# A change to a kernel

A Trainium2 kernel in raw Bass. Each change is traced through the code before it is run; then its result is given, and at the end why.

## The inputs

From the reference program:

~~~python
D_MODEL = 1024
BATCH = 1
SEQ = 512
DEPTH = 1
GRID_W = 64
CTX_LEN = 256
EPS = 1e-6
N_MOD = 6
SSD_EXPAND = 2
D_SSD = SSD_EXPAND * D_MODEL
SSD_HEADDIM = 64
SSD_HEADS = D_SSD // SSD_HEADDIM
SSD_GROUPS = 4
SSD_HPG = SSD_HEADS // SSD_GROUPS
SSD_STATE = 128
SSD_CONV = 3
SSD_CHUNK = 128
D_BC = SSD_GROUPS * SSD_STATE
D_XBC = D_SSD + 2 * D_BC
DT_MIN = 1e-3
DT_MAX = 1e-1
ATT_HEADS = 16
ATT_KV_HEADS = 4
ATT_GROUP = ATT_HEADS // ATT_KV_HEADS
ATT_HEADDIM = 64
WINDOW = 128
ATT_BLOCK = 128
D_Q = ATT_HEADS * ATT_HEADDIM
D_KV = ATT_KV_HEADS * ATT_HEADDIM
ROPE_BASE = 10000.0
D_FF = 2816
FFN_CONV = 3
N_BRANCH = 2
Z0 = 0
XBC0 = Z0 + D_SSD
DT0 = XBC0 + D_XBC
Q0 = DT0 + 2 * SSD_HEADS
K0 = Q0 + D_Q
V0 = K0 + D_KV
G0 = V0 + D_KV
D_IN = G0 + N_BRANCH * D_MODEL
CHUNK = 64
MEM_LEN = 256
NEG = -1e30
FOX_HEAD_DIM = 64
D_FOX = 3 * D_MODEL // 4
FOX_HEADS = D_FOX // FOX_HEAD_DIM
Q_BLOCK = 128
D_S5 = 3 * D_MODEL // 4
S5_GROUP = 16
S5_GROUPS = D_S5 // S5_GROUP
def setup_inputs(seed=0):
    out = dict(first_inputs(seed))
    for name, value in second_inputs(seed + 1).items():
        if name != "x":
            out[name + "_2"] = value
    return out
def setup_inputs(seed=0):
    import zlib
    import numpy as np
    out = dict(_drawn_inputs(seed))
    spreads = {}
    factors = {'ctx': 3.76,
     'b_mod': 5.101,
     'norm1_g': 4.253,
     'norm2_g': 3.496,
     'ssd_conv_b': 8.0,
     'ssd_d': 51.156,
     'ssd_norm_g': 6.457,
     'att_sink': 8.0,
     'ffn_conv_b': 8.0,
     'g_norm_2': 8.0,
     'g_mem_norm_2': 8.0,
     'g_final_2': 8.349,
     'b_merge_2': 41.701,
     'lam_re_2': 64.0,
     'lam_im_2': 64.0,
     'log_step_2': 62.712,
     's5_b_re_2': 64.0,
     's5_b_im_2': 64.0,
     's5_c_re_2': 64.0,
     's5_c_im_2': 64.0,
     'b_glu_2': 64.0}
    for name, (base, spread) in spreads.items():
        noise = np.random.default_rng([zlib.crc32(name.encode()), seed]).standard_normal(out[name].shape)
        drawn = base * np.exp(spread * noise) if base else spread * noise
        out[name] = __import__('jax').numpy.asarray(drawn.astype(out[name].dtype))
    for name, factor in factors.items():
        out[name] = (out[name] * factor).astype(out[name].dtype)
    return out
~~~

## The kernel

This version passes the check below. Parts that the changes do not touch are left out, as marked.

~~~python
from contextlib import ExitStack
import numpy as np
import concourse.bass as bass
from concourse import mybir
ALU = mybir.AluOpType
ACT = mybir.ActivationFunctionType
F32 = mybir.dt.float32
F32R = mybir.dt.float32r
BF16 = mybir.dt.bfloat16
AXX = mybir.AxisListType.X
P = 128
EPS = 1e-6
L = 512
# ... lines 14 to 36 left out
    def wait_ge(self, points):
        for name, v in points:
            if self.seen.get(name, 0) < v:
                self.seen[name] = v
                self.e.wait_ge(self.sems[name], v)
    def here(self):
        return [self.recent]
class Signal:
    def __init__(self, table, sems, sem, name, engine=None, by=1):
        sems[name] = sem
        self.table, self.sem, self.name, self.engine, self.by, self.n = table, sem, name, engine, by, 0
    def mark(self, *events):
        self.n += self.by
        if self.engine is not None:
            self.engine.recent = (self.name, self.n)
        for k in events:
            self.table.points.setdefault(k, []).append((self.name, self.n))
        return self.sem, self.by
    def so_far(self):
        return [(self.name, self.n)]
class Ring:
    def __init__(self, table, name, slots):
        self.table, self.name, self.slots, self.i = table, name, slots, 0
        self.users = [None] * len(slots)
    def take(self, use):
        k = self.i % len(self.slots)
        self.i += 1
        before, self.users[k] = self.users[k], use
        self.table.slots[self.name, use] = self.slots[k]
        return self.slots[k], before
# ... lines 67 to 73 left out
def merge(*tasks):
    whole = [sum(c for c, _ in t) for t in tasks]
    at, done, out = [0] * len(tasks), [0.0] * len(tasks), []
    while any(a < len(t) for a, t in zip(at, tasks)):
        _, i = min((done[i], i) for i, t in enumerate(tasks) if at[i] < len(t))
        cost, steps = tasks[i][at[i]]
        out += steps
        done[i] += cost / whole[i]
        at[i] += 1
    return out
CHUNKS = {0: [4, 5, 0, 1, 2], 1: [5, 4, 3, 2, 1]}
def ssd_steps(g):
    t = [(1.5, [("xt", g, 4), ("xt", g, 5)])]
    t.append((3.0, [("xt", g, c) for c in range(4)]))
    t.append((1.0, [("bt", g)]))
# ... lines 89 to 102 stand in the diff
            lead = []
        else:
            t.append((1.0, [("keep", g, c)]))
    return t
def xbc_steps(g):
    out, tail = [], []
    for i in range(6):
        out.append((8.5 if i < 5 else 5.5, tail + [("xbc", g, i)]))
        tail = [("conv", g, i)]
    return out + [(0.0, tail)]
# ... lines 113 to 129 left out
def window_steps():
    def shape(i):
# ... lines 132 to 189 left out
def powers_ops():
    ops = [("a", "first", 0)] + [("a", "double", k) for k in (1, 2, 4)] + [("a", "turn", 0)]
    ops += [("z8", "phase", i) for i in range(3)]
    for tab in ("z8", "q8"):
        ops.append((tab, "first", 0))
# ... lines 195 to 197 left out
N_POW = len(powers_ops())
def order():
    o = [("init",), ("norm1",)]
# ... lines 201 to 207 stand in the diff
    o += [("a2",)] + sum((s for _, s in z_steps(3)), []) + [("yrms",), ("fence", "ssd"), ("rope",)]
    o += [("q", 8), ("q", 9), ("kswap",)] + [("q", m) for m in range(8)]
    o += merge(window_steps(), gate_steps())
# ... lines 211 to 271 left out
    w, m, kt, _, _ = g
# ... lines 273 to 287 left out
        for _, _, split in self.blocks:
# ... lines 289 to 296 left out
def program(nc, A, out, plan, before):
    ctx = ExitStack()
    with ctx:
        table, sems = Table(), {}
        def signal(name, engine=None, by=1):
            return Signal(table, sems, ctx.enter_context(nc.semaphore(name)), name, engine, by)
        def at(*event):
            return before.points[event] if before else []
        def slot(ring, use):
            return before.slots[ring, use] if before else 0
        def take(engine, ring, use):
            k, user = ring.take(use)
            if user is not None:
                engine.wait_ge(at("free", ring.name, user))
            return k
        PE, ACTE, DVE, POOL, SP = (Engine(e, sems, n) for e, n in (
            (nc.tensor, "PE"), (nc.scalar, "ACT"), (nc.vector, "DVE"), (nc.gpsimd, "POOL"), (nc.sync, "SP")))
        FOUR = (PE, ACTE, DVE, POOL)
        gemm_done, mod_done, sums_done, turned = (signal(n, PE) for n in ("gemm_done", "mod_done", "sums_done", "turned"))
        ssd_done, scores_done, mixed, s5_done = (signal(n, PE) for n in ("ssd_done", "scores_done", "mixed", "s5_done"))
        w_high, x_high, a_moved, a_func, a_step = (signal(n, ACTE) for n in ("w_high", "x_high", "a_moved", "a_func", "a_step"))
# ... lines 318 to 324 stand in the diff
                                       "spill_out", "s5_in", "x_back", "o_out", "k_out", "k_in", "y5_in"))
        u_out = [signal(f"u_out{i}", by=16) for i in range(2)]
        y5_out = [signal(f"y5_out{i}", by=16) for i in range(2)]
        u_in = [signal(f"u_in{i}", by=16) for i in range(3)]
        def sbuf(name, shape, kb, dt=F32):
            return nc.alloc_sbuf_tensor_at(name, shape, dt, offset=384 + int(kb * 1024))
        cursor = [40 * 1024]
        def small(name, shape, dt=F32):
            n = int(np.prod(shape[1:])) * (2 if dt == BF16 else 4)
# ... lines 334 to 354 left out
        def C(name):
# ... lines 356 to 371 left out
        CTs = [sbuf(f"CTs{i}", [P, L], 117 + 13 * i) for i in (0, 1)]
        xsc_ = sbuf("xsc_", [P, 4, LC], 132)
        xtok = sbuf("xtok", [P, 6, 512], 136)
        Btok = sbuf("Btok", [P, 6, 128], 148)
# ... lines 376 to 387 stand in the diff
        csm, wdec, etot = sbuf("csm", [P, 6, 64], 219), sbuf("wdec", [P, 6, 64], 220.5), sbuf("etot", [P, 6, 64], 222)
        csd = A["csd"]
        kT = sbuf("kT", [P, 2, LT], 106)
# ... lines 391 to 475 left out
        def bank(use, ring, wide=1):
# ... lines 477 to 483 left out
            table.slots["bank", use] = b
            return b
        def bank_of(use):
            return slot("bank", use)
        def heads(x):
            return x.rearrange("p (r q) -> p r q", q=64)
# ... lines 490 to 495 stand in the diff
            n = i // 4
            lo, hi = max(n - 1, 0), min(n + 1, 3)
            nw = hi - lo + 1
            return n, i % 4, lo, hi, nw, 512 - nw * 128, nw * 128 + 256
        sq_ring = Ring(table, "sq", [0, 1])
        sq1_ring = Ring(table, "sq1", [0, 1])
        sqm_ring = Ring(table, "sqm", [0, 1])
# ... lines 503 to 512 left out
        def tensor_program():
# ... lines 514 to 576 left out
            for s in plan.order:
# ... lines 578 to 592 left out
                elif k == "dt":
# ... lines 594 to 601 left out
                    elif s[1] == 2:
                        b5, b6, b7 = (bank(("cum", i), (b,)) for i, b in enumerate((5, 6, 7)))
                        PE.wait_ge(at("log decay"))
                        e.matmul(wide6(b5)[:, :, 0:32], C("trif"), la[:, :, 0:32], start=True, stop=True)
                        e.matmul(wide6(b6)[:, :, 32:64], C("trib"), la[:, :, 32:64], start=True, stop=True)
                        e.matmul(wide6(b7), ones, la[:, :, :], start=True, stop=True).then_inc(*ssd_done.mark(("cumulated",)))
                    else:
                        b = bank("csturn", (3,))
                        PE.wait_ge(at("step weights"))
                        for c in range(4):
                            last = e.transpose(ps[0:64, b, c * 128:c * 128 + 128], csm[:, c, :], ident)
                        last.then_inc(*turned.mark(("sums turned",)))
# ... lines 614 to 637 left out
                elif k == "cb":
# ... lines 639 to 641 left out
                    for c in range(4):
                        t = slice(c * 128, (c + 1) * 128)
                        last = e.matmul(ps[:, b, t], BTs[g % 2][:, t], CTs[g % 2][:, t], start=True, stop=True)
                    last.then_inc(*ssd_done.mark(("cb", g)))
                elif k == "out":
                    _, g, c = s
                    b = bank(s, (5,))
                    PE.wait_ge(at("E", g, c))
                    for d in (0, 1):
                        PE.wait_ge(at("C scaled", g, c, d))
                        PE.wait_ge(at("entering", g, d, c))
# ... lines 653 to 661 stand in the diff
                elif k == "yrms":
                    rms("y")
                elif k == "rms":
# ... lines 665 to 682 left out
                elif k == "q":
# ... lines 684 to 689 left out
                    e.matmul(ps[:, b, :], C("perm"), x, start=True, stop=True).then_inc(*scores_done.mark(("permuted", m)))
# ... lines 691 to 815 left out
                elif k == "mpt":
# ... lines 817 to 821 left out
                    last.then_inc(*turned.mark(("mp turned", h, kb), *[("mP read", h)] * (kb == 1)))
# ... lines 823 to 835 left out
        def scalar_program():
# ... lines 837 to 847 left out
            def square(n, k, x, ring, buf, T):
                i = take(ACTE, ring, (n, k))
                e.activation(buf[:, i, 0:T], x, ACT.Square).then_inc(*a_func.mark(("square", n, k)))
            def root(n):
                _, r, tmp, T, _ = NORM[n]
                for t0 in range(0, T, L):
                    t1 = min(t0 + L, T)
                    ACTE.wait_ge(at("mean square", n, t0))
                    e.activation(tmp[:, 0, t0:t1], r[:, t0:t1], ACT.Sqrt).then_inc(*a_func.mark(("root", n, t0)))
            def high_part(x, k, src, *made):
                ACTE.wait_ge(list(made))
                dst = PAIR[x][0](k)
                e.copy(as_time(dst) if len(src.shape) == 3 else dst, src).then_inc(*x_high.mark(("high part", x, k)))
            def softplus(n, x, u, w, o):
                ACTE.wait_ge(at("abs", n))
                e.activation(u, u, ACT.Exp, scale=-1.0).then_inc(*a_func.mark(("exp abs", n)))
                ACTE.wait_ge(at("one plus", n))
# ... lines 865 to 876 stand in the diff
                last = e.activation(dst, S, ACT.Exp, bias=sm[:, 1:2], scale=scale, accum_out=sm[:, 2:3])
                if sink is None:
                    last.then_inc(*a_func.mark(event, drained))
                else:
                    last.then_inc(*a_func.mark(drained))
                    e.activation(sm[:, 3:4], sink, ACT.Exp, bias=sm[:, 1:2]).then_inc(*a_func.mark(event))
            for t, s in enumerate(plan.order):
                k = s[0]
                split_high(plan.upto[t])
                if k == "init":
                    ACTE.wait_ge(at("constants"))
                    e.activation(tmp16[:, :], V("c", 0, 16), ACT.Tanh, scale=0.5).then_inc(*a_func.mark(("tanh c",)))
# ... lines 889 to 897 left out
                elif k == "dt":
# ... lines 899 to 903 left out
                    elif s[1] == 1:
                        e.activation(rows[:, 64:128], rows[:, 64:128], ACT.Exp).then_inc(*a_func.mark(("a",)))
                        softplus("dt", flat(dt_), flat(csm), flat(wdec), flat(etot))
                    elif s[1] == 2:
                        ACTE.wait_ge(at("to end"))
                        e.activation(etot[:, :, :], wide6(bank_of(("cum", 2))), ACT.Exp).then_inc(
                            *a_func.mark(("chunk decay",), ("out of", ("cum", 2))))
                        ACTE.wait_ge(at("to end clamped"))
# ... lines 912 to 918 stand in the diff
                    m, cols = gemm_of(src)[1], gemm_of(src)[4]
                    for t0, t1 in cols:
                        key = (g, i, t0 > 0)
                        dst = (xsl[g % 2][:, i, :] if t0 == 0 else xsc_[:, i, :]) if i < 4 else BTs[g % 2][:, t0:t1] if i == 4 else CTs[g % 2][:, :]
                        ACTE.wait_ge(at("gemm", src, t0))
                        if g >= 2:
                            ACTE.wait_ge(at("group read", g - 2))
# ... lines 926 to 928 left out
                        taps(("x",) + key, ps[:, bank_of((src, t0)), 0:t1 - t0], t1 - t0, m, CW, dst)
                        j = take(ACTE, sq_ring, ("conv",) + key)
                        ACTE.wait_ge(at("taps", "x", *key))
# ... lines 932 to 940 stand in the diff
                            ACTE.wait_ge(at("y", g - 1, 3))
                        e.copy(xtok[:, c, :], ps[:, bank_of(s), :]).then_inc(*a_moved.mark(("x turned out", g, c), ("out of", s)))
                elif k == "bt":
                    g = s[1]
                    for c0, c1 in ((0, 4), (4, 6)):
                        ACTE.wait_ge(at("b turned", g, c0))
                        if g:
                            ACTE.wait_ge(at("y", g - 1, 3))
                        e.copy(Btok[:, c0:c1, :].rearrange("p a b -> p (a b)"), ps[:, bank_of(("bt", g, c0)), 0:(c1 - c0) * 128]).then_inc(
# ... lines 950 to 967 stand in the diff
                    i = take(ACTE, sq_ring, s)
                    ACTE.wait_ge(at("gemm", src, 0))
                    e.activation(sq[:, i, :], ps[:, bank_of((src, 0)), :], ACT.Tanh, scale=0.5).then_inc(*a_func.mark(("tanh z", m)))
                    ACTE.wait_ge(at("y gated", m))
                    e.activation(sq[:, i, :], yg[:, j, :], ACT.Square).then_inc(*a_func.mark(("y squared", m)))
                    e.activation(yg[:, j, :], yg[:, j, :], ACT.Copy, scale=V("sg", m)).then_inc(*a_step.mark())
                    ACTE.wait_ge(ACTE.here())
                    e.dma_start(A["ysc"][:, m, :], yg[:, j, :]).then_inc(*y_out.mark(("y stored", m)))
                elif k == "tmout":
                    _, name, q, c = s
                    if name == "w_v":
                        ACTE.wait_ge(at("group read", 2))
# ... lines 980 to 983 left out
                elif k == "kout":
                    m = s[1]
                    ACTE.wait_ge(at("group read", 2))
# ... lines 987 to 994 left out
                elif k == "fence":
# ... lines 996 to 1002 left out
                    if s[1] == "ssd":
                        ACTE.wait_ge(at("y stored", 15))
# ... lines 1005 to 1227 left out
        def vector_program():
# ... lines 1229 to 1240 left out
            def after_last():
                DVE.wait_ge(DVE.here())
# ... lines 1243 to 1393 left out
            for t, s in enumerate(plan.order):
                k = s[0]
                split_low(plan.upto[t])
                if k == "init":
                    DVE.wait_ge(at("constants"))
                    e.tensor_copy(maskb[:, 0, :], ident).then_inc(*v_made.mark())
                    e.tensor_copy(maskb[:, 1:3, :].rearrange("p a b -> p (a b)"), cst[:, 512:768]).then_inc(*v_made.mark(("bf16 masks",)))
# ... lines 1401 to 1404 left out
                    e.tensor_scalar(cs_[:, :], cs_[:, :], 0.5, None, ALU.mult).then_inc(*v_made.mark(("silu c",)))
# ... lines 1406 to 1409 left out
                elif k == "norm1":
# ... lines 1411 to 1414 left out
                    for j in range(8):
                        e.tensor_tensor(xin[:, j, :], xin[:, j, :], rstd1[:, :], ALU.mult).then_inc(*v_made.mark(("x normed", j)))
                elif k == "mod":
                    m = s[1]
                    DVE.wait_ge(at("modulation", m))
                    e.tensor_tensor(modS[:, m:m + 1, :], ps[:, bank_of(s), 0:2].rearrange("p (m s) -> p m s", s=2),
                                    V("bmod", m).unsqueeze(2).to_broadcast([P, 1, 2]), ALU.add).then_inc(
                        *v_moved.mark(("out of", s), ("mod", m)))
                elif k == "h1":
# ... lines 1424 to 1430 left out
                    e.tensor_scalar(v[:, 0:L], xin[:, j, 0:L], A1[:, j, 0:1], modS[:, j, 0:1], ALU.mult, ALU.add).then_inc(*v_made.mark())
# ... lines 1432 to 1434 left out
                elif k == "dt":
                    if s[1] == 1:
                        DVE.wait_ge(at("dt turned"))
                        e.tensor_tensor(dt_[:, :, :], wide6(bank_of("dtok")), rows[:, 0:64].unsqueeze(1).to_broadcast([P, 6, 64]), ALU.add).then_inc(
# ... lines 1439 to 1442 left out
                        e.scalar_tensor_tensor(out=la[:, :, :], in0=dt_[:, :, :], scalar=-1.0,
                                               in1=rows[:, 64:128].unsqueeze(1).to_broadcast([P, 6, 64]), op0=ALU.mult, op1=ALU.mult).then_inc(
                            *v_step.mark(("log decay",)))
                    elif s[1] == 2:
                        DVE.wait_ge(at("cumulated"))
                        for i, h in ((0, slice(0, 32)), (1, slice(32, 64))):
                            e.tensor_copy(csm[:, :, h], wide6(bank_of(("cum", i)))[:, :, h]).then_inc(*v_moved.mark(("out of", ("cum", i))))
                        after_last()
                        e.tensor_tensor(wdec[:, :, :], wide6(bank_of(("cum", 2))), csm[:, :, :], ALU.subtract).then_inc(*v_step.mark(("to end",)))
                        after_last()
                        e.tensor_scalar(flat(wdec), flat(wdec), 0.0, None, ALU.min).then_inc(*v_step.mark(("to end clamped",)))
                        DVE.wait_ge(at("decay to end"))
                        e.tensor_tensor(wdec[:, :, :], wdec[:, :, :], dt_[:, :, :], ALU.mult).then_inc(*v_step.mark(("step weights",)))
# ... lines 1456 to 1461 stand in the diff
                    m, cols = gemm_of(src)[1], gemm_of(src)[4]
                    for t0, t1 in cols:
                        key = (g, i, t0 > 0)
                        dst = (xsl[g % 2][:, i, :] if t0 == 0 else xsc_[:, i, :]) if i < 4 else BTs[g % 2][:, t0:t1] if i == 4 else CTs[g % 2][:, :]
                        taps(("x",) + key, ps[:, bank_of((src, t0)), 0:t1 - t0], t1 - t0, m, CW, dst, ("out of", (src, t0)))
                        th = sq[:, slot("sq", ("conv",) + key), 0:t1 - t0]
                        DVE.wait_ge(at("tanh", "x", *key))
                        e.scalar_tensor_tensor(out=dst, in0=th, scalar=1.0, in1=dst, op0=ALU.add, op1=ALU.mult).then_inc(
                            *v_made.mark(("x",) + key, ("free", "sq", ("conv",) + key)))
                elif k == "xt":
                    _, g, c = s
                    if c % 2:
# ... lines 1474 to 1476 left out
                        e.tensor_copy(xtok[:, c, :], ps[:, bank_of(s), :]).then_inc(*v_moved.mark(("x turned out", g, c), ("out of", s)))
                elif k == "state":
# ... lines 1479 to 1481 left out
                    if n == 0:
                        DVE.wait_ge(at("sums stored"))
                        DVE.wait_ge(at("state", g, d, n))
                        e.tensor_copy(dst, ps[:, bank_of(s), :]).then_inc(*v_moved.mark(("out of", s)))
                    else:
                        c, h0 = CHUNKS[d][n], d * 32 + g * 8
                        last = st0[:, :] if n == 1 else st[:, d, use - 1 if d == 0 else use + 1, :]
                        DVE.wait_ge(at("chunk decay"))
                        DVE.wait_ge(at("out of", ("state", g, d, n - 1)))
                        e.tensor_tensor(heads(stt_[:, :]), heads(last), head_scale(etot[:, c, h0:h0 + 8]), ALU.mult).then_inc(*v_step.mark())
# ... lines 1492 to 1495 left out
                        e.tensor_tensor(dst, stt_[:, :], ps[:, bank_of(s), :], ALU.add).then_inc(
                            *v_moved.mark(("entering", g, d, use), ("out of", s)))
                elif k == "cbm":
# ... lines 1499 to 1534 stand in the diff
                        DVE.wait_ge(at("y stored", 4 * g - 1))
                    DVE.wait_ge(at("y", g, c))
                    for j in range(4):
                        e.scalar_tensor_tensor(out=yg[:, j, c * 128:(c + 1) * 128], in0=xsl[g % 2][:, j, c * 128:(c + 1) * 128],
                                               scalar=V("dsk", 4 * g + j), in1=ps[:, bank_of(("out", g, c)), j * 128:(j + 1) * 128],
                                               op0=ALU.mult, op1=ALU.add).then_inc(
                            *v_moved.mark(*[("out of", ("out", g, c))] * (j == 3), *[("group read", g), ("y kept", g)] * (c == 3 and j == 3)))
                elif k == "zgate":
                    m = s[1]
                    src, j = ("z", m), m % 4
                    z = sq[:, slot("sq", s), :]
# ... lines 1546 to 1548 left out
                    e.tensor_tensor(yg[:, j, :], yg[:, j, :], z, ALU.mult).then_inc(*v_made.mark(("y gated", m)))
                    DVE.wait_ge(at("y squared", m))
                    if m == 0:
                        e.tensor_copy(acc[:, :], z).then_inc(*v_made.mark(("free", "sq", s), ("sum so far", "y", m)))
# ... lines 1553 to 1556 left out
                elif k == "a2":
                    DVE.wait_ge(at("mod", 47))
                    e.tensor_scalar(A2[:, :], modS[:, 32:40, 0], 1.0, None, ALU.add).then_inc(*v_made.mark())
                    after_last()
                    e.tensor_tensor(A2[:, :], A2[:, :], V("g2", 0, 8), ALU.mult).then_inc(*v_made.mark(("a2",)))
                elif k == "yrms":
                    rstd_of("y", 0.25 / 2048)
                    after_last()
                    e.tensor_scalar(rstd[:, :], rstd[:, :], 0.25, None, ALU.mult).then_inc(*v_made.mark())
# ... lines 1566 to 1576 left out
                elif k == "q":
# ... lines 1578 to 1588 left out
                    e.tensor_tensor(dst, dst, rt[:, i, :], ALU.add).then_inc(*v_made.mark(("rotated", m), ("free", "raw", m)))
# ... lines 1590 to 1850 left out
                    e.tensor_tensor(yf[:, m, :], x, yf[:, m, :], ALU.mult).then_inc(*v_made.mark(("free", "sq", src)))
# ... lines 1852 to 1867 left out
                    e.tensor_tensor(ym[:, h, :], x, ps[:, bank_of(s), :], ALU.mult).then_inc(*v_made.mark(("out of", s), ("free", "sq", src)))
# ... lines 1869 to 1898 left out
                elif k == "join":
# ... lines 1900 to 1902 left out
                    e.tensor_tensor(a, a, c, ALU.add).then_inc(*v_step.mark(("free", "gr", (2, m))))
                    if m >= 2:
                        DVE.wait_ge(at("free", "join", m - 2))
# ... lines 1906 to 1920 left out
        def pool_program():
# ... lines 1922 to 1924 left out
            def split_low(upto):
                while low[0] < min(upto, len(plan.blocks)):
# ... lines 1927 to 1931 left out
                    POOL.wait_ge(at("high", p))
                    e.tensor_tensor(wlo[:, i, 0:n], raww[:, p % RAWS, 0:n], whi[:, i, 0:n].bitcast(F32), ALU.subtract).then_inc(
                        *p_wlow.mark(("split", p), ("raw free", p)))
            def after_last():
                POOL.wait_ge(POOL.here())
            def low_part(x, k, src, *events):
                POOL.wait_ge(at("high part", x, k))
                l, h = PAIR[x][1](k), PAIR[x][0](k).bitcast(F32)
                if len(src.shape) == 3:
                    l, h = as_time(l), as_time(h)
                e.tensor_tensor(l, src, h, ALU.subtract).then_inc(*p_xlow.mark(("pair", x, k), *events))
            for t, s in enumerate(plan.order):
                k = s[0]
                split_low(plan.upto[t])
                if k == "state":
                    _, g, d, n = s
                    c, h0 = CHUNKS[d][n], d * 32 + g * 8
                    i = take(POOL, xw_ring, (g, d, n))
                    POOL.wait_ge(at("step weights"))
# ... lines 1951 to 1962 stand in the diff
                        POOL.wait_ge(at("x spilled"))
                        POOL.wait_ge(at("token major", "w_mv", 1, 1))
                        for j in range(8):
                            POOL.wait_ge(at("pair", "H", j))
                    else:
                        others(POOL, s[1])
# ... lines 1969 to 1978 left out
                elif k == "memh":
                    j = s[1]
                    POOL.wait_ge(at("pair", "pr", 21))
# ... lines 1982 to 1986 left out
                elif k == "s5tab":
# ... lines 1988 to 1993 left out
                    POOL.wait_ge(at("factor powers"))
                    POOL.wait_ge(at("B bar"))
                    if m:
                        POOL.wait_ge(at("B turned", m - 1, 1))
# ... lines 1998 to 2001 left out
                    e.tensor_tensor(o(0), o(0), tmp, ALU.subtract).then_inc(*p_step.mark(("B powers", m, 0)))
# ... lines 2003 to 2011 left out
                    POOL.wait_ge(at("phase powers"))
                    if m >= 2:
                        POOL.wait_ge(at("turns read", m - 2))
# ... lines 2015 to 2020 left out
                    e.tensor_tensor(r(0), r(0), tmp, ALU.subtract).then_inc(*p_step.mark())
# ... lines 2022 to 2026 left out
                    for q in (0, 1):
                        e.tensor_copy(magm[:, m % 2, q, :, 1:64], pk_[:, 4, n].unsqueeze(2).to_broadcast([P, 4, 63])).then_inc(
# ... lines 2029 to 2044 left out
        def sync_program():
# ... lines 2046 to 2055 left out
            def load_weights(upto):
                while loaded[0] < min(upto, len(plan.blocks)):
# ... lines 2058 to 2060 left out
                    if p >= RAWS:
                        SP.wait_ge(at("raw free", p - RAWS))
                    e.dma_start(raww[:, p % RAWS, 0:n], piece(key)).then_inc(*w_in[p % RAWS].mark(("landed", p)))
            for t, s in enumerate(plan.order):
                k = s[0]
                if k == "init":
                    e.dma_start(vc[:, :], A["vecs"]).then_inc(*const_in.mark())
                    e.dma_start(xin[:, :, 0:L], A["xT"]).then_inc(*x_in.mark())
# ... lines 2069 to 2074 stand in the diff
                elif k == "memload":
                    SP.wait_ge(at("product", 21))
                    e.dma_start(hm[:, :, :], A["memT"]).then_inc(*mem_in.mark(("memory in",)))
                elif k == "spill":
                    SP.wait_ge(at("x3", 7))
                    e.dma_start(A["xsc"], X[:, :, :]).then_inc(*spill_out.mark(("x spilled",)))
                elif k == "s5load":
                    others(SP, "two")
                    SP.wait_ge(at("x spilled"))
# ... lines 2084 to 2086 left out
                elif k == "u":
                    m = s[1]
                    SP.wait_ge(at("u", m))
                    e.dma_start(A["ud"][m].rearrange("g c t j -> (g c) (t j)"), uT[:, m % 2, :]).then_inc(*u_out[m % 2].mark(("u stored", m)))
                elif k == "s5u":
                    m = s[1]
                    SP.wait_ge(at("u stored", m))
                    if m >= 3:
                        SP.wait_ge(at("s5 out", m - 3))
                    for t in range(8):
                        e.dma_start(u8[16 * t:16 * t + 16, m % 3, :].rearrange("c (g j) -> c g j", j=64),
                                    A["ud"][m, :, :, t, :].rearrange("g c j -> c g j")).then_inc(*u_in[m % 3].mark(*[("u in chunks", m)] * (t == 7)))
                elif k == "s5k":
                    m = s[1]
                    SP.wait_ge(at("kernel out", m))
                    e.dma_start(A["kd"][m], Kt[:, m % 2, :]).then_inc(*k_out.mark(("kernel stored", m)))
                    SP.wait_ge(at("kernel stored", m))
                    if m:
                        SP.wait_ge(at("s5 out", m - 1))
                    else:
                        SP.wait_ge(at("no kernel"))
# ... lines 2108 to 2111 left out
                elif k == "s5gelu":
                    m = s[1]
                    SP.wait_ge(at("s5 y", m))
# ... lines 2115 to 2118 left out
                elif k == "yin":
                    for h in range(12):
                        SP.wait_ge(at("fattended", h))
                    SP.wait_ge(at("y5 stored", 4) + at("y5 stored", 5))
                    e.dma_start(ysv[:, :, :], A["yd"].rearrange("m g c t j -> (g c) m (t j)")).then_inc(*y5_in.mark(("y5 back",)))
                elif k == "xback":
                    others(SP, "glu")
                    SP.wait_ge(at("y5 gated", 5))
                    e.dma_start(X2[:, :, :], A["xsc"]).then_inc(*x_back.mark(("x back",)))
                elif k == "store":
                    j = s[1]
                    SP.wait_ge(at("result", j))
# ... lines 2131 to 2140 left out
def kernel(**inputs):
# ... lines 2142 to 2229 left out
        _np.ones((128, 128)), _np.cos(ang), sgn * _np.sin(ang)], axis=1).astype(f)
    def build(plan, before):
        nc = _bacc.Bacc("TRN2", target_bir_lowering=False, num_devices=1, dynamic_dma_scratch_size=256)
# ... lines 2233 to 2239 stand in the diff
        return nc, program(nc, A, out, plan, before)
    plan = Plan()
    _, table = build(plan, None)
    nc, _ = build(plan, table)
# ... lines 2244 to 2246 left out
~~~

## The check

Each version is built for the chip and then run in the instruction-level simulator with its race detector on. The run must end, and the outputs must be finite and agree with the reference within bounds. A version can fail by a data race, a semaphore race, a deadlock, NaN or inf, wrong values, a read of memory that it has not written, or a refusal by the build. The simulator fills memory that was never written with NaN and refuses most reads of bytes that still belong to an earlier tile.

## Change 1, to the kernel above

~~~diff
--- before.py
+++ after.py
@@ -89,14 +89,15 @@
     for d in (0, 1):
         t += [(2.2, [("state", g, d, n)]) for n in range(5)]
     def weights(c):
-        out = [[("cbm", g, c), ("decay", g, c, 0)], [("decay", g, c, 1)], [("scale", g, c, 0)], [("scale", g, c, 1)]]
+        out = [[("cbm", g, c), ("decay", g, c, 0), ("cscale", g, c, 0)], [("decay", g, c, 1), ("cscale", g, c, 1)],
+               [("scale", g, c, 0)], [("scale", g, c, 1)]]
         return [(2.0, s) for s in out]
     w = weights(0)
     w[0][1].insert(0, ("cb", g))
     t += w
     lead = [("both", g, 0)]
     for c in range(4):
-        t.append((6.5, lead + [("out", g, c)]))
+        t.append((6.5, lead + [("out", g, c), ("load", 4 * g + c + 2)]))
         if c < 3:
             t += weights(c + 1)
             t.append((1.0, [("both", g, c + 1), ("keep", g, c)]))
@@ -201,7 +202,7 @@
     for k in range(8):
         o += [("mod", k), ("mod", 8 + k), ("h1", k)]
     o += merge([(8.0, [("dt", i)]) for i in range(4)], xbc_steps(0))
-    o += merge(ssd_steps(0), xbc_steps(1))
+    o += [("load", 0), ("load", 1)] + merge(ssd_steps(0), xbc_steps(1))
     o += merge(ssd_steps(1), alternate(z_steps(0) + xbc_steps(2), mod_steps(range(16, 26))))
     o += merge(ssd_steps(2), alternate(z_steps(1) + xbc_steps(3), mod_steps(range(26, 36))))
     o += merge(ssd_steps(3), alternate(z_steps(2) + kv_steps(), mod_steps(range(36, 48))))
@@ -318,7 +319,7 @@
         v_wlow, v_xlow, v_moved, v_made, v_step = (signal(n, DVE) for n in ("v_wlow", "v_xlow", "v_moved", "v_made", "v_step"))
         p_wlow, p_xlow, p_made, p_step = (signal(n, POOL) for n in ("p_wlow", "p_xlow", "p_made", "p_step"))
         w_in = [signal(f"w_in{i}", by=16) for i in range(RAWS)]
-        bc_in = [signal(f"bc_in{i}", by=16) for i in range(3)]
+        bc_in = [signal(f"bc_in{i}", by=16) for i in range(4)]
         y_back = [signal(f"y_back{i}", by=16) for i in range(4)]
         const_in, x_in, cs_out, y_out, rope_in, swap_in, x_again, mem_in, spill_out, s5_in, x_back, o_out, k_out, k_in, y5_in = (
             signal(n, by=16) for n in ("const_in", "x_in", "cs_out", "y_out", "rope_in", "swap_in", "x_again", "mem_in",
@@ -376,12 +377,10 @@
         dtT = sbuf("dtT", [64, LT], 151)
         st = sbuf("st", [P, 2, 4, 512], 151)
         st0 = sbuf("st0", [P, 512], 167)
-        csT = sbuf("csT", [64, L], 167)
+        csT, ecsT = sbuf("csT", [64, L], 167), sbuf("ecsT", [64, L], 169)
         stt_ = sbuf("stt_", [P, 512], 169)
-        csbc = sbuf("csbc", [P, 3, 8, 128], 171)
-        cbm = sbuf("cbm", [P, 2, 128], 183)
-        Ew = sbuf("Ew", [P, 3, 8, 128], 184)
-        Cs = sbuf("Cs", [P, 2, 8, 128], 196)
+        ec = sbuf("ec", [P, 4, 2, 8, 128], 171)
+        cbm = sbuf("cbm", [P, 2, 128], 203)
         xw = sbuf("xw", [P, 2, 512], 204)
         yg = sbuf("yg", [P, 4, L], 208)
         dt_, la = sbuf("dt_", [P, 6, 64], 216), sbuf("la", [P, 6, 64], 217.5)
@@ -490,6 +489,8 @@
         def head_scale(x):
             return x.unsqueeze(2).to_broadcast([P, 8, 64])
         flat = lambda x: x.rearrange("p a b -> p (a b)")
+        inner = lambda g, c, d: ec[:, 2 * (c % 2) + d, 0, :, :]
+        outer = lambda g, c, d: ec[:, 2 * (c % 2) + d, 1, :, :]
         wide6 = lambda b: ps[:, b, 0:384].rearrange("p (c h) -> p c h", h=64)
         xcols = lambda g, j, c: xsl[g % 2][:, j, c * 128:(c + 1) * 128] if c < 4 else xsc_[:, j, (c - 4) * 128:(c - 3) * 128]
         def window(i):
@@ -653,9 +654,9 @@
                     for r in range(8):
                         o = ps[(r % 2) * 64:(r % 2) * 64 + 64, b, (r // 2) * 128:(r // 2 + 1) * 128]
                         h = slice(r * 64, r * 64 + 64)
-                        e.matmul(o, xtok[:, c, h], Ew[:, c % 2, r, :], start=True, stop=False)
-                        e.matmul(o, st[:, 0, c, h], Cs[:, 0, r, :], start=False, stop=False)
-                        last = e.matmul(o, st[:, 1, c, h], Cs[:, 1, r, :], start=False, stop=True)
+                        e.matmul(o, xtok[:, c, h], inner(g, c, 0)[:, r, :], start=True, stop=False)
+                        e.matmul(o, st[:, 0, c, h], outer(g, c, 0)[:, r, :], start=False, stop=False)
+                        last = e.matmul(o, st[:, 1, c, h], outer(g, c, 1)[:, r, :], start=False, stop=True)
                     last.then_inc(*ssd_done.mark(("y", g, c), *[("group read", g)] * (c == 3)))
                 elif k == "tm":
                     token_major(s)
@@ -865,12 +866,6 @@
                 e.activation(o, w, ACT.Ln).then_inc(*a_func.mark(("ln", n)))
             def taps(key, psum, T, m, names, dst):
                 e.activation(dst, psum, ACT.Identity, bias=V(names[3], m), scale=V(names[1], m)).then_inc(*a_func.mark(("middle tap",) + key))
-            def load_sums(g, c, d):
-                i = take(ACTE, bc_ring, (g, c, d))
-                ACTE.wait_ge(at("sums stored"))
-                e.dma_start(csbc[:, i, :, :], csd[d, g * 8:g * 8 + 8, c * 128:(c + 1) * 128].unsqueeze(0).to_broadcast([P, 8, 128])).then_inc(
-                    *bc_in[i].mark(("sums", g, c, d)))
-            bc_ring = Ring(table, "bc", [0, 1, 2])
             CW, FW = ("cw0", "cw1", "cw2", "cb"), ("fw0", "fw1", "fw2", "fb")
             def exp_row(dst, S, sm, scale, sink, event, ready, drained):
                 ACTE.wait_ge(ready)
@@ -912,7 +907,12 @@
                         e.activation(wdec[:, :, :], wdec[:, :, :], ACT.Exp).then_inc(*a_func.mark(("decay to end",)))
                     else:
                         ACTE.wait_ge(at("sums turned out"))
-                        e.dma_start(csd.rearrange("d h t -> (d h) t"), csT[:, :]).then_inc(*cs_out.mark(("sums stored",)))
+                        e.dma_start(csd[0].rearrange("d h t -> (d h) t"), csT[:, :]).then_inc(*cs_out.mark())
+                        e.activation(ecsT[:, :], csT[:, :], ACT.Exp).then_inc(*a_func.mark(("exp sums",)))
+                        ACTE.wait_ge(at("exp sums"))
+                        e.dma_start(csd[1].rearrange("d h t -> (d h) t"), ecsT[:, :]).then_inc(*cs_out.mark(("sums stored",)))
+                        ACTE.wait_ge(at("step clamped"))
+                        e.activation(la[:, 0:4, :], la[:, 0:4, :], ACT.Ln).then_inc(*a_func.mark(("log step",)))
                 elif k == "conv":
                     _, g, i = s
                     src = ("xbc", g, i)
@@ -932,9 +932,6 @@
                         e.activation(sq[:, j, 0:t1 - t0], dst, ACT.Tanh).then_inc(*a_func.mark(("tanh", "x") + key))
                 elif k == "xt":
                     _, g, c = s
-                    if c == 4:
-                        load_sums(g, 0, 0)
-                        load_sums(g, 0, 1)
                     if c % 2 == 0:
                         ACTE.wait_ge(at("x turned", g, c))
                         if g:
@@ -950,18 +947,13 @@
                             *a_moved.mark(("b rows", g), ("out of", ("bt", g, c0))))
                 elif k == "decay":
                     _, g, c, d = s
-                    i = slot("bc", (g, c, d))
+                    E = inner(g, c, d)
                     ACTE.wait_ge(at("sums", g, c, d))
-                    if c:
-                        ACTE.wait_ge(at("y", g, c - 1))
-                    elif g:
-                        ACTE.wait_ge(at("y", g - 1, 3))
-                    e.activation(Cs[:, d, :, :], csbc[:, i, :, :], ACT.Exp).then_inc(*a_func.mark(("exp sums", g, c, d), ("free", "bc", (g, c, d))))
-                    E = Ew[:, 2 if d else c % 2]
-                    ACTE.wait_ge(at("differences", g, c, d))
-                    e.activation(E, E, ACT.Exp).then_inc(*a_func.mark(("decays", g, c, d)))
-                    if c < 3:
-                        load_sums(g, c + 1, d)
+                    ACTE.wait_ge(at("step in the exponent"))
+                    for r in range(8):
+                        h = d * 32 + g * 8 + r
+                        last = e.activation(E[:, r, :], E[:, r, :], ACT.Exp, bias=la[:, c, h:h + 1])
+                    last.then_inc(*a_func.mark(("decays", g, c, d)))
                 elif k == "zgate":
                     m = s[1]
                     src, j = ("z", m), m % 4
@@ -1456,6 +1448,9 @@
                     elif s[1] == 3:
                         DVE.wait_ge(at("sums turned"))
                         e.tensor_copy(csT[:, :], ps[0:64, bank_of("csturn"), :]).then_inc(*v_moved.mark(("sums turned out",), ("out of", "csturn")))
+                        e.tensor_scalar(la[:, 0:4, :], dt_[:, 0:4, :], 1e-30, None, ALU.max).then_inc(*v_step.mark(("step clamped",)))
+                        DVE.wait_ge(at("log step"))
+                        e.tensor_tensor(la[:, 0:4, :], la[:, 0:4, :], csm[:, 0:4, :], ALU.subtract).then_inc(*v_step.mark(("step in the exponent",)))
                 elif k == "conv":
                     _, g, i = s
                     src = ("xbc", g, i)
@@ -1499,36 +1494,29 @@
                     _, g, c = s
                     cb = ps[:, bank_of(("cb", g)), c * 128:(c + 1) * 128]
                     DVE.wait_ge(at("cb", g))
+                    if c:
+                        DVE.wait_ge(at("weighted", g, c - 1, 1))
+                    elif g:
+                        DVE.wait_ge(at("weighted", g - 1, 3, 1))
                     e.tensor_tensor(cbm[:, 0, :], cb, C("trif"), ALU.mult).then_inc(*v_moved.mark())
                     e.tensor_tensor(cbm[:, 1, :], cb, C("trib"), ALU.mult).then_inc(
                         *v_moved.mark(("masked", g, c), *[("out of", ("cb", g))] * (c == 3)))
-                elif k == "decay":
+                elif k == "cscale":
                     _, g, c, d = s
-                    i, E = slot("bc", (g, c, d)), Ew[:, 2 if d else c % 2]
+                    DVE.wait_ge(at("x", g, 5, False))
                     DVE.wait_ge(at("sums", g, c, d))
-                    if d == 0 and c >= 2:
-                        DVE.wait_ge(at("y", g, c - 2))
-                    elif d == 0 and g:
-                        DVE.wait_ge(at("y", g - 1, c + 2))
-                    elif d and (c or g):
-                        DVE.wait_ge(at("E", g, c - 1) if c else at("E", g - 1, 3))
-                    for r in range(8):
-                        h = d * 32 + g * 8 + r
-                        e.tensor_scalar(E[:, r, :], csbc[:, i, r, :], csm[:, c, h:h + 1], 0.0, ALU.subtract, ALU.min).then_inc(
-                            *v_step.mark(*[("differences", g, c, d), ("free", "bc", (g, c, d))] * (r == 7)))
+                    e.tensor_tensor(outer(g, c, d), outer(g, c, d), CTs[g % 2][:, c * 128:(c + 1) * 128].unsqueeze(1).to_broadcast([P, 8, 128]),
+                                    ALU.mult).then_inc(*v_made.mark(("C scaled", g, c, d), *[("group read", g)] * (c == 3)))
                 elif k == "scale":
                     _, g, c, d = s
-                    E = Ew[:, 2 if d else c % 2]
                     DVE.wait_ge(at("decays", g, c, d))
                     DVE.wait_ge(at("masked", g, c))
-                    for r in range(8):
-                        h = d * 32 + g * 8 + r
-                        e.scalar_tensor_tensor(out=E[:, r, :], in0=E[:, r, :], scalar=dt_[:, c, h:h + 1], in1=cbm[:, d, :],
-                                               op0=ALU.mult, op1=ALU.mult).then_inc(*v_step.mark())
+                    e.scalar_tensor_tensor(out=inner(g, c, d), in0=inner(g, c, d), scalar=3e38, in1=cbm[:, d, :].unsqueeze(1).to_broadcast([P, 8, 128]),
+                                           op0=ALU.min, op1=ALU.mult).then_inc(*v_step.mark(("weighted", g, c, d)))
                 elif k == "both":
                     _, g, c = s
-                    after_last()
-                    e.tensor_tensor(Ew[:, c % 2, :, :], Ew[:, c % 2, :, :], Ew[:, 2, :, :], ALU.add).then_inc(*v_made.mark(("E", g, c)))
+                    DVE.wait_ge(at("weighted", g, c, 0) + at("weighted", g, c, 1))
+                    e.tensor_tensor(inner(g, c, 0), inner(g, c, 0), inner(g, c, 1), ALU.add).then_inc(*v_made.mark(("E", g, c)))
                 elif k == "keep":
                     _, g, c = s
                     if g:
@@ -1951,12 +1939,6 @@
                     POOL.wait_ge(at("x turned out", g, c))
                     e.tensor_tensor(heads(xw[:, i, :]), heads(xtok[:, c, :]), head_scale(wdec[:, c, h0:h0 + 8]), ALU.mult).then_inc(
                         *p_made.mark(("xw", g, d, n)))
-                elif k == "decay":
-                    _, g, c, d = s
-                    POOL.wait_ge(at("x", g, 5, False))
-                    POOL.wait_ge(at("exp sums", g, c, d))
-                    e.tensor_tensor(Cs[:, d, :, :], Cs[:, d, :, :], CTs[g % 2][:, c * 128:(c + 1) * 128].unsqueeze(1).to_broadcast([P, 8, 128]),
-                                    ALU.mult).then_inc(*p_made.mark(("C scaled", g, c, d), *[("group read", g)] * (c == 3)))
                 elif k == "fence":
                     fence(POOL, s[1])
                     if s[1] == "two":
@@ -2069,6 +2051,17 @@
                     e.dma_start(xin[:, :, L:LT], A["ctxT"]).then_inc(*x_in.mark(("inputs",)))
                     e.dma_start(rows[:, :], A["rows"]).then_inc(*const_in.mark())
                     e.dma_start(cst[:, :], A["consts"][:, 0:896]).then_inc(*const_in.mark(("constants",)))
+                elif k == "load" and s[1] < 16:
+                    n = s[1]
+                    g, c = n // 4, n % 4
+                    SP.wait_ge(at("sums stored"))
+                    if n >= 2:
+                        SP.wait_ge(at("y", (n - 2) // 4, (n - 2) % 4))
+                    for d in (0, 1):
+                        i = 2 * (n % 2) + d
+                        for q in (0, 1):
+                            e.dma_start(ec[:, i, q, :, :], csd[q, d, g * 8:g * 8 + 8, c * 128:(c + 1) * 128].unsqueeze(0).to_broadcast([P, 8, 128])).then_inc(
+                                *bc_in[i].mark(*[("sums", g, c, d)] * q))
                 elif k == "reload":
                     others(SP, "att")
                     e.dma_start(X[:, :, :], A["xT"]).then_inc(*x_again.mark(("x again",)))
@@ -2233,7 +2226,7 @@
         A = {}
         for name, x in arr.items():
             A[name] = nc.dram_tensor(f"in_{name}", x.shape, _mybir.dt.float32, kind="ExternalInput").ap()
-        for name, shape in (("csd", (2, 32, 512)), ("xsc", (128, 8, 512)), ("ysc", (128, 16, 512)), ("ud", (6, 8, 16, 8, 64)),
+        for name, shape in (("csd", (2, 2, 32, 512)), ("xsc", (128, 8, 512)), ("ysc", (128, 16, 512)), ("ud", (6, 8, 16, 8, 64)),
                             ("yd", (6, 8, 16, 8, 64)), ("kd", (6, 128, 128))):
             A[name] = nc.dram_tensor(name, shape, _mybir.dt.float32, kind="Internal").ap()
         out = nc.dram_tensor("out_0", (128, 8, 512), _mybir.dt.float32, kind="ExternalOutput").ap()
~~~

### Trace

1. The diff, hunk by hunk.
 - `ssd_steps`: adds `("cscale", g, c, d)` after each decay, and `("load", 4 * g + c + 2)` after each `out`.
 - `order`: puts loads 0 and 1 before `merge(ssd_steps(0), ...)`.
 - Signals: `bc_in` goes from 3 to 4.
 - Buffers: adds `ecsT` at 169. `ec` at 171 replaces `csbc`, `Ew` and `Cs`. `cbm` moves to 203.
 - `inner`/`outer` are views of `ec`; PE reads them in `out`.
 - ACT: drops `load_sums` and its ring. dt 3 stores sums and exp(sums), then takes Ln of `la`. `decay` becomes eight Exp instructions with a bias.
 - DVE: dt 3 rewrites `la`. `cbm` gains waits. `cscale` is new, `scale` is one instruction, and `both` has explicit waits.
 - POOL: loses `decay`. SP gains `load`. `csd` becomes (2, 2, 32, 512).

2. Space. `ec` holds 4·2·8·128·4 = 32768 bytes, so 171 to 203. `cbm` holds 2·128·4 = 1 KiB, 203 to 204, and `xw` starts at 204. `csT` and `ecsT` take 2 KiB each, 167 to 169 and 169 to 171. Everything meets edge to edge, and the top of the map does not move.

3. Does `ecsT` collide with `stt_`, also at 169? `stt_` is first written in `state` with n = 1. DVE has already passed n = 0, which has `DVE.wait_ge(at("sums stored"))`. `cs_out` counts 16 for the first DMA (no event) and 32 for the second, so that wait needs both stores complete. `csT` against `st0` closes with the same line.

4. dt 3 chain. DVE copies `csT`, then writes `la[:, 0:4, :]` from `dt_`. PE's readers of `la` finished before "cumulated", which DVE awaited in dt 2. ACT waits "sums turned out", issues the first DMA, does the Exp into `ecsT`, waits "exp sums", issues the second DMA, then waits "step clamped". DVE's clamp precedes its own wait on "log step", so there is no cycle. The final subtract reads `csm`, whose copies DVE waited for via `after_last()`. Ln of at least 1e-30 is about −69, finite.

5. Load indices. Load n has g = n // 4 and c = n % 4, with slots 2·(n % 2) + d. Since 4g is even, n % 2 equals c % 2, matching `inner` and `outer`. Load 0 fills slots 0 and 1; load 1 fills 2 and 3. Load 2, after `out(0,0)`, refills 0 and 1 behind y(0,0). Load 6 waits y(1,0); load 15, after `out(3,1)`, waits y(3,1). Loads 16 and 17 fail `s[1] < 16`, and no other printed branch takes them. Source `csd[q, d, 8 rows, 128]` broadcasts to [P, 8, 128], the shape of `ec[:, i, q, :, :]`.

6. Is everything in a slot finished when y(n−2) is reached? PE read `inner(…,0)` and both `outer` views before marking y. `inner(…,1)` is read by `both`, which marks E, and PE awaited E before `out`. ACT's Exp and DVE's products precede E or "C scaled". So the refill is ordered after every access.

7. Two DMAs share `bc_in[i]`. The Trainium skill on DMA warns that a partial count can be filled by another transfer. Here "sums" is marked only with q = 1, so the wait is for 32, 64, …, the total of all issued so far. The next pair on that semaphore waits for y, which follows the consumers' waits. No ambiguous count remains.

8. Could SP's in-order waits deadlock the weights? Load n stands right after `out` n−2, and y(n−2) depends on earlier steps and earlier loads only. Decay for chunk c+1 needs load 4g+c+1, placed after `out(g, c−1)` or, for g's first two chunks, in the previous group or at the start. The weight waits use `upto`; `load_weights` is printed, but its call in the SP loop and the computation of `upto` are left out. The printed waits form no cycle.

9. Older tenants of 171 to 203: SP now writes after "sums stored" alone, earlier than `Ew` and `Cs` were written. "sums stored" lies after the dt product. Buffers declared in unseen lines cannot be checked; the printed declarations in that range are the replaced ones.

10. ACT `decay`: eight Exp instructions, increment only on the last. Does "decays" cover rows 0 to 6? The skill's page on PSUM calls the ScalarE queue strict FIFO, so the seven rows precede the eighth on that engine. The skill's warning about missing waits within one engine is for a following reader on that same engine, while the reader here is DVE behind a semaphore. The bias `la[:, c, h:h+1]` is a legal [P, 1] operand, with "step in the exponent" awaited.

11. `cscale`: DVE waits "x" (g,5) and "sums", then multiplies in place by `CTs` broadcast with stride 0. PE waits "C scaled" for both d. `group read` now carries DVE points for c = 3, so `conv` of g+2 still waits for the CTs readers. POOL's removed step took only its own waits with it.

12. `cbm` rewrite: waits "weighted" of the previous chunk with d = 1. d = 0 was earlier on the same `v_step` count, so both reads are finished. `scale` waits "decays" and "masked", `both` waits both weights, and PE waits E. The chain holds.

13. Values. The old exponent was min(cs_t − cs_s, 0), times dt. The new one is exp(cs_t + ln dt − cs_s). On kept entries they agree. On masked entries the difference is positive, and over 128 steps it may exceed about 88, so Exp can give inf. Does it become NaN? `scalar=3e38, ... op0=ALU.min, op1=ALU.mult` makes it 3e38 first, and `cbm` is exactly 0 there, giving 0. The forward and backward masks serve d = 0 and 1 as before. `outer` is C times exp(cs), the same product as the old `Cs`.

14. What remains of step 13: inf may exist in `inner` between Exp and `scale`. The printed check asks for finite outputs; whether it objects to a transient inf cannot be read from the code. That is the main risk, and it would be E.

15. Weighing. Order, space, counts and values all close. The riskiest new access is SP's refill of `ec`, closed by `SP.wait_ge(at("y", (n - 2) // 4, (n - 2) % 4))`. A pass is forecast, with the transient inf as the leading alternative.

Verdict before the run: it passes the check (chance of passing: 69 in 100).

### Result

The version produced NaN or inf.

~~~text
NonfiniteError: dt.float32@ec_90_set:[[8192, 128], [1, 128]]_acted has 2407 nonfinite elements, 14.691162109375%
~~~

## Trying a fix

Steps 13 and 14 found it: 2407 of one `E[:, r, :]` row's 128 by 128 results, 14.69 percent, are nonfinite, which the check refuses before `scalar=3e38` acts. The exponent must be bounded before Exp; `csm` bounds all eight rows in one DVE instruction.

~~~diff
--- before.py
+++ after.py
@@ -951,4 +951,5 @@
                     ACTE.wait_ge(at("sums", g, c, d))
                     ACTE.wait_ge(at("step in the exponent"))
+                    ACTE.wait_ge(at("sums bounded", g, c, d))
                     for r in range(8):
                         h = d * 32 + g * 8 + r
@@ -1502,4 +1503,10 @@
                     e.tensor_tensor(cbm[:, 1, :], cb, C("trib"), ALU.mult).then_inc(
                         *v_moved.mark(("masked", g, c), *[("out of", ("cb", g))] * (c == 3)))
+                elif k == "decay":
+                    _, g, c, d = s
+                    h0 = d * 32 + g * 8
+                    DVE.wait_ge(at("sums", g, c, d))
+                    e.tensor_tensor(inner(g, c, d), inner(g, c, d), csm[:, c, h0:h0 + 8].unsqueeze(2).to_broadcast([P, 8, 128]),
+                                    ALU.min).then_inc(*v_step.mark(("sums bounded", g, c, d)))
                 elif k == "cscale":
                     _, g, c, d = s
~~~

With min(cs_t, cs_s) the exponent is at most ln dt apart from rounding, so Exp stays finite. Kept entries keep cs_t, since the sums fall along the scan. DVE bounds after its load and ACT waits for that, so no cycle and no new space arise. What may still be hidden is an older tenant of the range from 171 to 203 in left-out lines, or the rounding of the combined bias. Chance of passing: 80 in 100.

The patched version passed the check.

The run confirms that bounding the sums with `csm` before Exp removes the nonfinite values and keeps the outputs within bounds; the patched version was not run on a chip. The patch cures the fault. It gives up ACT's direct start after the load: each `decay` now waits for one DVE instruction. The `ALU.min` with 3e38 in `scale` stays, though the new bound leaves it no work.

## Why change 1 failed

The rule that decides the case is that a nonfinite result of an activation fails where it is written, even if a later instruction would mask it; it comes from the message (`_acted`). Before the change, `ALU.subtract, ALU.min` with 0.0 held the exponent at or below zero before Exp.

On a chip the code's own clamp would probably turn +inf into 3e38 and the zero mask into 0, so likely only the checker objects; not run.

The trace in hindsight. Step 13 derived the inf correctly ("Exp can give inf") but closed it with the 3e38 clamp, looking only at the value that is multiplied by `cbm`. Step 14 then left "whether it objects to a transient inf" open and step 15 forecast a pass. The printed check fails a version by "NaN or inf" and separately demands finite outputs; read as covering an activation's results on the way, as the message shows, it decides the case. The removed line with `csm[:, c, h:h + 1], 0.0, ALU.subtract, ALU.min` was the sign that the passing kernel needed a bound before the Exp of the differences. Step 13 did not ask how often the bound is passed: for one head in one 128-step chunk the message shows about one entry in seven.

Step 8's "no cycle" and step 9's closing on printed declarations stay limited as they said. Steps 2 and 7 hold in their numbers: 32768 bytes for `ec`, 32 per `bc_in` pair.

To carry over. When a change moves a clamp from before an exponential to after it, bound the exponent on entries a mask will later zero, and treat a nonfinite value in any activation's result as a failure of this check.
